# A change to a kernel

A Trainium2 kernel in raw Bass for eight cores. Each change is traced through the code before it is run; then its result is given, and at the end why.

## The inputs

From the reference program:

~~~python
D_MODEL = 1024
BATCH = 8
SEQ = 2048
DEPTH = 1
CHUNK = 64
D_RNN = D_MODEL // 2
RNN_BLOCKS = 8
RNN_BLOCK_W = D_RNN // RNN_BLOCKS
RNN_CONV_W = 4
RG_C = 8.0
ATT_HEAD_DIM = 64
D_ATT = D_MODEL // 2
N_ATT_HEADS = D_ATT // ATT_HEAD_DIM
LOOKBACK = 8
BAND = (LOOKBACK + 1) * CHUNK
REL_CLIP = 128
D_MIX = D_RNN + D_ATT
D_IN = 2 * D_RNN + 3 * D_ATT
D_FF = 2816
FFN_CONV_W = 3
EPS = 1e-6
ADA_SCALE = 0.5
NEG_INF = -1e30
kernel_name = "hybrid_rglru_chunkattn_convffn_adaln"
def setup_inputs(seed: int = 0) -> dict:
    key = jax.random.key(seed)
    ks = jax.random.split(key, 24)
    f32 = jnp.float32
    nrm = lambda k, shape, s: jax.random.normal(k, shape, f32) * s
    u = jax.random.uniform(ks[12], (DEPTH, D_RNN), f32, 0.9, 0.999)
    return {
        "x": nrm(ks[0], (BATCH, SEQ, D_MODEL), 1.0),
        "c": nrm(ks[1], (BATCH, D_MODEL), 1.0),
        "ada_w": nrm(ks[2], (DEPTH, D_MODEL, 6 * D_MODEL), ADA_SCALE * D_MODEL ** -0.5),
        "ada_b": nrm(ks[3], (DEPTH, 6 * D_MODEL), 0.02),
        "norm1_g": 1.0 + nrm(ks[4], (DEPTH, D_MODEL), 0.02),
        "w_in": nrm(ks[5], (DEPTH, D_MODEL, D_IN), D_MODEL ** -0.5),
        "rnn_conv_w": nrm(ks[6], (DEPTH, RNN_CONV_W, D_RNN), RNN_CONV_W ** -0.5),
        "rnn_conv_b": nrm(ks[7], (DEPTH, D_RNN), 0.02),
        "rg_wa": nrm(ks[8], (DEPTH, RNN_BLOCKS, RNN_BLOCK_W, RNN_BLOCK_W), RNN_BLOCK_W ** -0.5),
        "rg_ba": nrm(ks[9], (DEPTH, D_RNN), 0.02),
        "rg_wx": nrm(ks[10], (DEPTH, RNN_BLOCKS, RNN_BLOCK_W, RNN_BLOCK_W), RNN_BLOCK_W ** -0.5),
        "rg_bx": nrm(ks[11], (DEPTH, D_RNN), 0.02),
        "rg_lambda": jnp.log(u) - jnp.log1p(-u),
        "rel_bias": nrm(ks[13], (DEPTH, N_ATT_HEADS, 2 * REL_CLIP + 1), 0.5),
        "w_out": nrm(ks[14], (DEPTH, D_MIX, D_MODEL), D_MIX ** -0.5),
        "norm2_g": 1.0 + nrm(ks[15], (DEPTH, D_MODEL), 0.02),
        "w_up": nrm(ks[16], (DEPTH, D_MODEL, 2 * D_FF), D_MODEL ** -0.5),
        "ffn_conv_w": nrm(ks[17], (DEPTH, FFN_CONV_W, 2 * D_FF), FFN_CONV_W ** -0.5),
        "ffn_conv_b": nrm(ks[18], (DEPTH, 2 * D_FF), 0.02),
        "w_down": nrm(ks[19], (DEPTH, D_FF, D_MODEL), D_FF ** -0.5),
        "final_g": 1.0 + nrm(ks[20], (D_MODEL,), 0.02),
    }
~~~

## The kernel

This version passes the check below. Parts that the changes do not touch are left out, as marked.

~~~python
import contextlib
import numpy as np
import concourse.bass as bass
import concourse.mybir as mybir
from concourse.bass_utils import run_bass_kernel_spmd
F32 = mybir.dt.float32
BF16 = mybir.dt.bfloat16
ALU = mybir.AluOpType
AF = mybir.ActivationFunctionType
S = 2048
D = 1024
NCORE = 8
DFF = 2816
NFC = DFF // 128
EPS = 1e-6
NU = 4
B0 = 16512
SB_END = 229344
LAG = 3
TR = {0: (0, 1), 1: (0, 3), 2: (0, 5), 3: (0, 7), 4: (0, 7), 5: (2, 7), 6: (4, 7), 7: (6, 7)}
INP = [(p, mc, t) for p in (0, 1) for t in range(4) for mc in range(4)]
INP += [(p, mc, t) for p in (2, 3) for mc in range(4) for t in range(4)]
INP += [(4, t16, t16 // 4) for t16 in range(16)]
N_IN = len(INP)
def evicted_by_act(n):
    p = INP[n][0]
    if p == 0:
        return n % 2 == 0
    if p == 1:
        return True
    return n % 4 != 3
EV_A = list(np.cumsum([evicted_by_act(n) for n in range(N_IN)]))
EV_V = list(np.cumsum([not evicted_by_act(n) for n in range(N_IN)]))
def mixed_order():
    out, ia, ib, piece = [], 0, 0, 4
    while ia < 40 or ib < 48:
        if ia < 40 and (ib == 48 or ia * 48 <= ib * 36):
            out.append(("R", ia // 10, ia % 10))
            ia += 1
        else:
            out.append(("I", 32 + ib, 0))
            ib += 1
# ... lines 43 to 46 left out
MIX = mixed_order()
def att_steps():
    out = []
    for c in range(4):
        for qt in range(4):
            js = [4] + [j for j in (0, 1, 2, 3, 5, 6, 7) if 4 * qt - 4 + j >= 0]
            for idx, j in enumerate(js):
                tlo, thi = TR[j]
                out.append(dict(c=c, qt=qt, u=c * 4 + qt, gkb=4 * qt - 4 + j, tlo=tlo, nco=(thi - tlo + 1) * 64,
                                q0=qt * 512 + tlo * 64, d0=(tlo - 2 * j + 8) * 64, first=idx == 0, last=idx == len(js) - 1))
    return out
ATT = att_steps()
N_ATT = len(ATT)
def build_program():
    nc = bass.Bass("TRN2", target_bir_lowering=False)
    def din(name, shape):
        return nc.dram_tensor(name, list(shape), F32, kind="ExternalInput").ap()
    xT = din("xT", [D, S])
    cT = din("cT", [128, 8])
    ada_w = din("ada_w", [D, 6 * D])
    ada_bT = din("ada_bT", [128, 48])
    n1g = din("n1g", [128, 8])
    n2g = din("n2g", [128, 8])
    nfg = din("nfg", [128, 8])
    w_in = din("w_in", [D, 2560])
    cw = din("cw", [128, 16])
# ... lines 73 to 85 left out
    x2d = nc.dram_tensor("x2d", [D, S], F32, kind="Internal").ap()
    outT = nc.dram_tensor("outT", [D, S], F32, kind="ExternalOutput").ap()
    ada_v = ada_w.rearrange("(kc p) n -> p kc n", p=128)
    win_v = w_in.rearrange("(kc p) n -> p kc n", p=128)
    wout_v = w_out.rearrange("(kc p) n -> p kc n", p=128)
    off = [B0]
    def alloc(name, shape, dt, at=None):
        nbytes = int(np.prod(shape[1:])) * (4 if dt == F32 else 2)
        if at is None:
            at = off[0]
            off[0] += (nbytes + 31) // 32 * 32
            assert off[0] <= SB_END, (name, off[0])
        return nc.alloc_sbuf_tensor_at(name, list(shape), dt, offset=at)
    prm = alloc("prm", [128, 576], F32)
    pc = [0]
    def pslot(n):
        pc[0] += n
        assert pc[0] <= 576
        return prm[:, pc[0] - n:pc[0]]
    p_c, p_adab, p_mod = pslot(8), pslot(48), pslot(48)
    p_n1g, p_n2g, p_nfg = pslot(8), pslot(8), pslot(8)
    p_gm1, p_gm2 = pslot(8), pslot(8)
    p_cw, p_cb, p_ba, p_bx, p_lam, p_cl = pslot(16), pslot(4), pslot(4), pslot(4), pslot(4), pslot(4)
    p_tmp, p_fcw, p_fcb = pslot(8), pslot(132), pslot(44)
    sh1, sc1, g1m = p_mod[:, 0:8], p_mod[:, 8:16], p_mod[:, 16:24]
    sh2, sc2, g2m = p_mod[:, 24:32], p_mod[:, 32:40], p_mod[:, 40:48]
    ones_bf = alloc("ones_bf", [128, 128], BF16)
    LOW0 = off[0]
    c_bf = alloc("c_bf", [128, 8], BF16)
    ident_bf = alloc("ident_bf", [128, 128], BF16)
    wabd = alloc("wabd", [128, 512], BF16)
    wxbd = alloc("wxbd", [128, 512], BF16)
    Etab = alloc("Etab", [128, 8, 640], BF16)
    STAGE0 = off[0]
    xfull = alloc("xfull", [128, 8, 2048], F32)
    xrp = alloc("xrp", [128, 4, 2056], BF16, at=STAGE0)
    gg = alloc("gg", [128, 4, 2048], BF16, at=STAGE0 + 16448)
    qs = alloc("qs", [128, 4, 2048], BF16, at=STAGE0 + 16448 + 16384)
    ks = alloc("ks", [128, 4, 2048], BF16, at=STAGE0 + 16448 + 32768)
    off[0] = STAGE0 + 16448 + 49152
    hy = alloc("hy", [128, 8, 2048], BF16)
    vt = alloc("vt", [128, 16, 512], BF16)
    TMP0 = off[0]
    t_acc = alloc("t_acc", [128, 1024], F32)
    t_xcb = [alloc("t_xcb%d" % i, [128, 1024], BF16) for i in range(2)]
    t_A = [alloc("t_A%d" % i, [128, 1024], F32) for i in range(2)]
    t_B = [alloc("t_B%d" % i, [128, 1024], F32) for i in range(2)]
    t_C = [alloc("t_C%d" % i, [128, 1024], F32) for i in range(2)]
    rstd = alloc("rstd", [128, 2048], F32, at=TMP0)
    sqb = [alloc("sqb%d" % i, [128, 2048], BF16, at=TMP0 + 8192 + 4096 * i) for i in range(2)]
    wring = [alloc("wring%d" % i, [128, 8, 512], BF16) for i in range(3)]
    pbuf = [alloc("pbuf%d" % i, [128, 2, 512], BF16) for i in range(4)]
    rden = alloc("rden", [128, 512], F32, at=TMP0)
    aring = [alloc("aring%d" % i, [128, 8, 512], BF16) for i in range(2)]
    h2 = alloc("h2", [128, 8, 2048], BF16, at=STAGE0 + 32832)
    x2t = [alloc("x2t%d" % i, [128, 8, 512], F32, at=STAGE0 + 98368 + 16384 * i) for i in range(3)]
    sq2 = [alloc("sq2_%d" % i, [128, 512], BF16, at=STAGE0 + 65600 + 1024 * i) for i in range(2)]
    rstd2 = [alloc("rstd2_%d" % i, [128, 512], F32, at=STAGE0 + 65600 + 2048 + 2048 * i) for i in range(2)]
    ntmp = [alloc("ntmp%d" % i, [128, 512], F32, at=STAGE0 + 65600 + 6144 + 2048 * i) for i in range(4)]
    uring = [alloc("uring%d" % i, [128, 8, 256], BF16, at=LOW0 + 4096 * i) for i in range(NU)]
    gbuf = alloc("gbuf", [128, NFC, 2048], BF16, at=STAGE0 + 65600)
    CA0 = STAGE0 + 65600 + 90112
    ca0 = [[alloc("ca0_%d%d" % (i, k), [128, 1024], F32, at=CA0 + 4096 * (2 * i + k)) for k in range(2)] for i in range(2)]
    ca1 = [alloc("ca1_%d" % k, [128, 1024], F32, at=CA0 + 4096 * (4 + k)) for k in range(2)]
    WD1 = LOW0 + 4096 * NU
    WD2 = CA0 + 24576
    assert WD2 == STAGE0 + 180288 and WD2 + 3 * 5632 <= SB_END and WD1 + 5 * 5632 <= STAGE0 + 32832
    wdt = [alloc("wdt%d" % m, [128, NFC, 128], BF16, at=WD2 + 5632 * m if m < 3 else WD1 + 5632 * (m - 3)) for m in range(8)]
    x2f = [alloc("x2f%d" % i, [128, 8, 512], F32, at=STAGE0 + 32832 + 16384 * i) for i in range(2)]
    sq3 = [alloc("sq3_%d" % i, [128, 512], BF16, at=LOW0 + 1024 * i) for i in range(2)]
    rstd3 = [alloc("rstd3_%d" % i, [128, 512], F32, at=LOW0 + 2048 + 2048 * i) for i in range(2)]
    psum = nc.alloc_psum_tensor("psum", [128, 4096], F32)
    psv = psum.rearrange("p (b n) -> p b n", n=512)
    def bank(i, n=512, c0=0):
        return psum[:, i * 512 + c0:i * 512 + c0 + n]
    def banks2(i):
        return psum[:, i * 512:i * 512 + 1024]
    stack = contextlib.ExitStack()
    def sem(name):
        return stack.enter_context(nc.semaphore("s_" + name))
    prm_in, wg_in, tab_in = sem("prm_in"), sem("wg_in"), sem("tab_in")
    x_in = [sem("x_in%d" % i) for i in range(8)]
    w_in_s = [sem("w_in%d" % i) for i in range(3)]
    a_in = [sem("a_in%d" % i) for i in range(2)]
    x2_in = [sem("x2_in%d" % i) for i in range(3)]
    x2_st = [sem("x2_st%d" % i) for i in range(4)]
    u_in = [sem("u_in%d" % i) for i in range(NU)]
    wd_in = [sem("wd_in%d" % i) for i in range(8)]
    xf_in = [[sem("xf_in%d_%d" % (i, k)) for k in range(2)] for i in range(2)]
    out_st = [sem("out_st%d" % i) for i in range(2)]
    cst, c_rdy, gate_rdy, mod_v, gm1_r, xn = (sem(n) for n in ("cst", "c_rdy", "gate_rdy", "mod_v", "gm1_r", "xn"))
    a_pre, sq1, rs1, h1 = (sem(n) for n in ("a_pre", "sq1", "rs1", "h1"))
    n1_mm, mod_mm, in_mm, in_a, in_v = (sem(n) for n in ("n1_mm", "mod_mm", "in_mm", "in_a", "in_v"))
    cv_a, cv_v, xc, rg_mm, rg_t, rg_i, rg_a, rg_sq = (sem(n) for n in ("cv_a", "cv_v", "xc", "rg_mm", "rg_t", "rg_i", "rg_a", "rg_sq"))
    gx, rb, hs, a2, yr = (sem(n) for n in ("gx", "rb", "hs", "a2", "yr"))
    etm, qk_mm, ex, pv_mm, rd, ya = (sem(n) for n in ("etm", "qk_mm", "ex", "pv_mm", "rd", "ya"))
    gm2_r, out_mm, x2v, sq2s, n2_mm, rs2, nt, h2s = (
        sem(n) for n in ("gm2_r", "out_mm", "x2v", "sq2s", "n2_mm", "rs2", "nt", "h2s"))
    up_mm, ci, cm1, cm, si, gmul = (sem(n) for n in ("up_mm", "ci", "cm1", "cm", "si", "gmul"))
    dn_mm, dv, fsq, f_mm, rsf, fsc_v, fsc_a, fsc_p = (
        sem(n) for n in ("dn_mm", "dv", "fsq", "f_mm", "rsf", "fsc_v", "fsc_a", "fsc_p"))
    NP = [(kind, i) for kind, n in (("ada", 4), ("win", 5), ("wout", 2)) for i in range(n)]
    piece_no = {k: n for n, k in enumerate(NP)}
    piece_src = {"ada": ada_v, "win": win_v, "wout": wout_v}
    def w_slot(kind, i):
        n = piece_no[kind, i]
        return n % 3, 16 * (n // 3 + 1)
    def w_free(pe_side, n):
        kind, i = NP[n - 3]
        if kind == "ada":
            pe_side.wait_ge(mod_mm, i + 1)
        else:
            pe_side.wait_ge(in_mm, 16 * (i + 1))
    def sp_program(h):
        for dst, src in ((p_c, cT), (p_adab, ada_bT), (p_n1g, n1g), (p_cw, cw), (p_cb, cb), (p_ba, rba), (p_bx, rbx),
                         (p_lam, rlam), (p_n2g, n2g), (p_nfg, nfg), (p_fcw, fcw), (p_fcb, fcb)):
            h.dma_start(out=dst, in_=src[:, :]).then_inc(prm_in, 16)
        for kc in range(8):
            h.dma_start(out=xfull[:, kc, :], in_=xT[kc * 128:(kc + 1) * 128, :]).then_inc(x_in[kc], 16)
        h.wait_ge(pv_mm, N_ATT)
        h.wait_ge(ya, 16)
        h.wait_ge(yr, 8)
        def load_x(t):
            for m in range(8):
                h.dma_start(out=x2t[t % 3][:, m, :], in_=xT[m * 128:(m + 1) * 128, t * 512:(t + 1) * 512]).then_inc(x2_in[t % 3], 16)
        for t in range(3):
            load_x(t)
        for t in range(4):
            for m in range(8):
                h.wait_ge(x2v, 8 * t + m + 1)
                h.dma_start(out=x2d[m * 128:(m + 1) * 128, t * 512:(t + 1) * 512], in_=x2t[t % 3][:, m, :]).then_inc(x2_st[t], 16)
            if t == 0:
                h.wait_ge(nt, 8)
                h.wait_ge(x2_st[0], 128)
                load_x(3)
        def load_x2(t):
            h.wait_ge(x2_st[t], 128)
            for m in range(8):
                h.dma_start(out=x2f[t % 2][:, m, :], in_=x2d[m * 128:(m + 1) * 128, t * 512:(t + 1) * 512]).then_inc(xf_in[t % 2][m // 4], 16)
        h.wait_ge(up_mm, 8 * NFC)
        load_x2(0)
        load_x2(1)
        for t in range(4):
            for m in range(8):
                if m % 4 == 3:
                    h.wait_ge(fsc_p, 2 * t + m // 4 + 1)
                else:
                    h.wait_ge(fsc_v, 6 * t + m - m // 4 + 1)
                h.dma_start(out=outT[m * 128:(m + 1) * 128, t * 512:(t + 1) * 512], in_=x2f[t % 2][:, m, :]).then_inc(out_st[t % 2], 16)
# ... lines 235 to 239 left out
    def pool_program(h):
        issued = [0]
        def issue_pieces(upto):
            while issued[0] < min(upto, len(NP)):
                n = issued[0]
                if n >= 3:
                    w_free(h, n)
                kind, i = NP[n]
                h.dma_start(out=wring[n % 3][:], in_=piece_src[kind][:, :, i * 512:(i + 1) * 512]).then_inc(w_in_s[n % 3], 16)
                issued[0] += 1
        def issue_a(i):
            if i >= 6:
                h.wait_ge(mod_mm, i - 1)
            else:
                h.wait_ge(h1, 16)
            h.dma_start(out=aring[i % 2][:], in_=ada_v[:, :, i * 512:(i + 1) * 512]).then_inc(a_in[i % 2], 16)
# ... lines 256 to 260 left out
        issue_a(5)
        h.dma_start(out=ident_bf[:], in_=ident[:, :]).then_inc(tab_in, 16)
        h.dma_start(out=Etab[:], in_=tbias.rearrange("h p n -> p h n")).then_inc(tab_in, 16)
        for what, j, k in MIX:
            if what == "R" and k in (2, 5):
# ... lines 266 to 268 left out
                if c >= 2:
                    h.wait_ge(hs, c if hf == 0 else c - 1)
                    h.wait_ge(yr, c - 1)
                h.tensor_tensor(t_B[hf][:], t_A[hf][:], t_A[hf][:], ALU.mult).then_inc(a2, 1)
            elif what == "R" and k in (8, 9):
                hf = k - 8
                c = 2 * j + hf
# ... lines 276 to 278 left out
                g = gg[:, j, hf * 1024:(hf + 1) * 1024]
                h.tensor_tensor(g, g, t_B[hf][:], ALU.mult).then_inc(yr, 1)
            elif what == "M" and j + 2 < 12:
                issue_a(j + 2)
            elif what == "I" and j in (48, 64):
                issue_pieces(issued[0] + 1)
        h.wait_ge(pv_mm, N_ATT)
        un = [0]
        def issue_u(upto):
            while un[0] < min(upto, NFC):
                n = un[0]
                if n >= NU:
                    h.wait_ge(up_mm, 8 * (n - NU + 1))
                h.dma_start(out=uring[n % NU][:].rearrange("p k n -> p (k n)"), in_=wup[n]).then_inc(u_in[n % NU], 16)
                un[0] += 1
        def issue_d(m):
            h.dma_start(out=wdt[m][:].rearrange("p k n -> p (k n)"), in_=wdn[m]).then_inc(wd_in[m], 16)
        issue_u(NU)
        for t in range(4):
            for m in range(8):
                i = 8 * t + m
                if m == 0:
                    h.wait_ge(rs2, 2 * t + 2)
                if i >= 4:
                    h.wait_ge(h2s, i - 3)
                h.wait_ge(x2v, i + 1)
                h.tensor_tensor(ntmp[i % 4][:], x2t[t % 3][:, m, :], rstd2[t % 2][:], ALU.mult).then_inc(nt, 1)
            if t == 2:
                for m in range(3):
                    issue_d(m)
        def gate(f, half):
            k = 2 * f + half
            h.wait_ge(si, k + 1)
            h.wait_ge(cm, 4 * f + 2 + half + 1)
            if f == 0 and half == 0:
                h.wait_ge(h2s, 32)
                for t in range(4):
                    h.wait_ge(x2_st[t], 128)
            h.tensor_tensor(gbuf[:, f, half * 1024:(half + 1) * 1024], ca0[f % 2][half][:], ca1[half][:], ALU.mult).then_inc(gmul, 1)
        h.wait_ge(out_mm, 32)
        for f in range(NFC):
            gate(f, 0)
# ... lines 321 to 324 left out
        for t in range(4):
            for m in (3, 7):
                h.wait_ge(fsc_a, 2 * t + m // 4 + 1)
                h.wait_ge(rsf, 2 * t + 2)
                x = x2f[t % 2][:, m, :]
                h.tensor_tensor(x, x, rstd3[t % 2][:], ALU.mult).then_inc(fsc_p, 1)
    def pe_program(h):
        h.wait_ge(cst, 1)
        def mod_piece(i, slot, ready, landed, at):
            h.wait_ge(landed, at)
            if i >= 1:
                h.wait_ge(mod_v, i)
            for jj in range(4):
                j = i * 4 + jj
                for kc in range(8):
                    ins = h.matmul(bank(3, 1, j), slot[:, kc, jj * 128:(jj + 1) * 128], c_bf[:, kc:kc + 1], start=kc == 0, stop=kc == 7)
            ins.then_inc(mod_mm, 1)
# ... lines 342 to 372 left out
        for what, j, k in MIX:
# ... lines 374 to 397 left out
        h.wait_ge(rg_i, 8)
        h.wait_ge(tab_in, 32)
        h.wait_ge(etm, 16)
        def scores(k):
            g = ATT[k]
            c, nco, sb = g["c"], g["nco"], 4 * (k % 2)
            if k >= 2:
                h.wait_ge(ex, k - 1)
            for e in range(2):
                pr = slice(e * 64, (e + 1) * 64)
                h.matmul(bank(sb + e, nco), ks[pr, c, g["gkb"] * 128:(g["gkb"] + 1) * 128], qs[pr, c, g["q0"]:g["q0"] + nco], start=True, stop=False)
            for e in range(2):
                ins = h.matmul(bank(sb + e, nco), ident_bf[:], Etab[:, 2 * c + e, g["d0"]:g["d0"] + nco], start=False, stop=True)
            ins.then_inc(qk_mm, 1)
        def values(k):
            g = ATT[k]
            c, nco, u = g["c"], g["nco"], g["u"]
            ob, db = (2, 3) if u % 2 == 0 else (6, 7)
            h.wait_ge(ex, k + 1)
            if g["first"] and u >= 2:
                h.wait_ge(ya, u - 1)
            c0 = g["tlo"] * 64
            for e in range(2):
                pr = slice(e * 64, (e + 1) * 64)
                hh = 2 * c + e
                h.matmul(psum[pr, ob * 512 + c0:ob * 512 + c0 + nco], vt[:, g["gkb"], hh * 64:(hh + 1) * 64], pbuf[k % 4][:, e, 0:nco],
                         start=g["first"], stop=g["last"])
            for e in range(2):
                pr = slice(e * 64, (e + 1) * 64)
                ins = h.matmul(psum[pr, db * 512 + c0:db * 512 + c0 + nco], ones_bf[:, 0:64], pbuf[k % 4][:, e, 0:nco],
                               start=g["first"], stop=g["last"])
            ins.then_inc(pv_mm, 1)
        for k in range(N_ATT + LAG):
            if k < N_ATT:
                scores(k)
            if k >= LAG:
                values(k - LAG)
        h.wait_ge(ya, 16)
        h.wait_ge(yr, 8)
        def n2_sum(i):
            t, m = i // 8, i % 8
            h.wait_ge(sq2s, i + 1)
            if m == 0 and t >= 2:
                h.wait_ge(rs2, 2 * (t - 2) + 1)
            h.matmul(bank(6 + t % 2), ones_bf[:], sq2[i % 2][:], start=m == 0, stop=m == 7).then_inc(n2_mm, 1)
        for i in range(2):
            slot, at = w_slot("wout", i)
            h.wait_ge(w_in_s[slot], at)
        for t in range(4):
            for m in range(8):
                g = t * 8 + m
                slot, at = w_slot("wout", m // 4)
                mo = (m % 4) * 128
                if g >= 6:
                    h.wait_ge(x2v, g - 5)
                for kc in range(8):
                    y = gg[:, kc, t * 512:(t + 1) * 512] if kc < 4 else hy[:, kc, t * 512:(t + 1) * 512]
                    ins = h.matmul(bank(g % 6), wring[slot][:, kc, mo:mo + 128], y, start=kc == 0, stop=kc == 7)
                ins.then_inc(out_mm, 1)
                if g >= 2:
                    n2_sum(g - 2)
        def up_tile(f, part, t):
            for kc in range(8):
                ins = h.matmul(bank(4 * part + t), uring[f % NU][:, kc, part * 128:(part + 1) * 128], h2[:, kc, t * 512:(t + 1) * 512],
                               start=kc == 0, stop=kc == 7)
            ins.then_inc(up_mm, 1)
        h.wait_ge(u_in[0], 16)
        for part in range(2):
            for t in range(3):
                if part == 0 and t == 0:
                    h.wait_ge(h2s, 8)
                    h.wait_ge(x2v, 31)
                elif part == 0 and t == 1:
                    h.wait_ge(h2s, 16)
                    h.wait_ge(x2v, 32)
                elif part == 0:
                    h.wait_ge(h2s, 24)
                up_tile(0, part, t)
            if part == 0:
                n2_sum(30)
                n2_sum(31)
        h.wait_ge(h2s, 32)
        up_tile(0, 0, 3)
        up_tile(0, 1, 3)
        for f in range(1, NFC):
            h.wait_ge(u_in[f % NU], 16 * (f // NU + 1))
            for part in range(2):
                h.wait_ge(cm, 4 * (f - 1) + 2 * part + 2)
                for t in range(4):
                    up_tile(f, part, t)
        def last_sum(i):
            t, m = i // 8, i % 8
            h.wait_ge(fsq, i + 1)
            if m == 0 and t >= 2:
                h.wait_ge(rsf, 2 * (t - 2) + 1)
            h.matmul(bank(6 + t % 2), ones_bf[:], sq3[i % 2][:], start=m == 0, stop=m == 7).then_inc(f_mm, 1)
        def down_part(dg, ka, kb):
            t, m = dg // 8, dg % 8
            for kc in range(ka, kb):
                ins = h.matmul(bank(dg % 6), wdt[m][:, kc, :], gbuf[:, kc, t * 512:(t + 1) * 512], start=kc == 0, stop=kc == NFC - 1)
            if kb == NFC:
                ins.then_inc(dn_mm, 1)
# ... lines 500 to 520 left out
    def act_program(h):
        h.wait_ge(prm_in, 192)
        h.activation(p_tmp, p_c, AF.Tanh, scale=0.5).then_inc(a_pre, 1)
        h.activation(p_cl, p_lam, AF.Exp, scale=-1.0).then_inc(a_pre, 1)
        h.wait_ge(a_pre, 2)
        h.activation(p_cl, p_cl, AF.Ln, bias=1.0).then_inc(a_pre, 1)
        for kc in range(8):
            h.wait_ge(x_in[kc], 16)
            if kc >= 2:
                h.wait_ge(n1_mm, kc - 1)
            h.activation(sqb[kc % 2][:], xfull[:, kc, :], AF.Square).then_inc(sq1, 1)
        h.wait_ge(n1_mm, 8)
        h.activation(rstd[:], psum[:, 2048:4096], AF.Ln, bias=EPS, scale=1.0 / D).then_inc(rs1, 1)
        h.wait_ge(rs1, 1)
        h.activation(rstd[:], rstd[:], AF.Exp, scale=-0.5).then_inc(rs1, 1)
        for hf in range(2):
            hs_ = slice(hf * 1024, (hf + 1) * 1024)
            for kc in range(8):
                h.wait_ge(xn, 8 * hf + kc + 1)
                if hf == 0 and kc == 0:
                    h.wait_ge(mod_v, 4)
                h.activation(hy[:, kc, hs_], xfull[:, kc, hs_], AF.Identity, bias=sh1[:, kc:kc + 1]).then_inc(h1, 1)
        def in_evict(n):
            if not evicted_by_act(n):
                return
            p, mc, t = INP[n]
            h.wait_ge(in_mm, n + 1)
            if n == 0:
                h.wait_ge(h1, 16)
            cs = slice(t * 512, (t + 1) * 512)
            if p == 0:
                h.activation(xrp[:, mc, 8 + t * 512:8 + (t + 1) * 512], bank(n % 3), AF.Copy).then_inc(in_a, 1)
            elif p == 1:
                h.activation(gg[:, mc, cs], bank(n % 3), AF.Gelu_apprx_tanh).then_inc(in_a, 1)
            elif p == 2:
                h.activation(qs[:, mc, cs], bank(n % 3), AF.Copy, scale=0.125).then_inc(in_a, 1)
            elif p == 3:
                h.activation(ks[:, mc, cs], bank(n % 3), AF.Copy).then_inc(in_a, 1)
            else:
                h.activation(vt[:, mc, :], bank(n % 3), AF.Copy).then_inc(in_a, 1)
        for n in range(32):
            in_evict(n)
        for what, j, k in MIX:
            if what == "I":
                in_evict(j)
            elif what == "R" and k in (0, 3):
# ... lines 567 to 569 left out
                if c == 0:
                    h.wait_ge(in_a, int(EV_A[15]))
                    h.wait_ge(in_v, int(EV_V[15]))
                    h.wait_ge(cst, 5)
                else:
                    h.wait_ge(xc, c)
                h.activation(t_acc[:], xrp[:, j, c0:c0 + 1024], AF.Identity, bias=p_cb[:, j:j + 1],
                             scale=p_cw[:, j * 4 + 3:j * 4 + 4]).then_inc(cv_a, 1)
            elif what == "R" and k in (1, 4):
                hf = k // 4
                c = 2 * j + hf
# ... lines 581 to 585 left out
                h.wait_ge(rg_mm, 2 * c + 1)
                h.activation(t_A[hf][:], banks2(4), AF.Tanh, bias=p_ba[:, j:j + 1], scale=0.5).then_inc(rg_t, 1)
                h.wait_ge(rg_mm, 2 * c + 2)
                h.activation(t_C[hf][:], banks2(6), AF.Tanh, bias=p_bx[:, j:j + 1], scale=0.5).then_inc(rg_i, 1)
                h.wait_ge(rg_t, c + 1)
                h.activation(t_A[hf][:], t_A[hf][:], AF.Exp, bias=p_cl[:, j:j + 1], scale=p_cl[:, j:j + 1]).then_inc(rg_a, 1)
            elif what == "R" and k == 6:
                for hf in range(2):
                    h.wait_ge(a2, 2 * j + hf + 1)
                    h.activation(t_B[hf][:], t_B[hf][:], AF.Sqrt, bias=0.25, scale=-0.25).then_inc(rg_sq, 1)
        for k in range(N_ATT):
            nco, sb = ATT[k]["nco"], 4 * (k % 2)
            h.wait_ge(qk_mm, k + 1)
            if k >= 4:
                h.wait_ge(pv_mm, k - 3)
            h.activation(pbuf[k % 4][:, :, 0:nco], psv[:, sb:sb + 2, 0:nco], AF.Exp).then_inc(ex, 1)
        for t in range(4):
            for m in range(8):
                i = 8 * t + m
                h.wait_ge(x2v, i + 1)
                if i >= 2:
                    h.wait_ge(n2_mm, i - 1)
                h.activation(sq2[i % 2][:], x2t[t % 3][:, m, :], AF.Square).then_inc(sq2s, 1)
            h.wait_ge(n2_mm, 8 * t + 8)
            if t >= 2:
                h.wait_ge(nt, 8 * (t - 1))
            h.activation(rstd2[t % 2][:], bank(6 + t % 2), AF.Ln, bias=EPS, scale=1.0 / D).then_inc(rs2, 1)
            h.wait_ge(rs2, 2 * t + 1)
            h.activation(rstd2[t % 2][:], rstd2[t % 2][:], AF.Exp, scale=-0.5).then_inc(rs2, 1)
            for m in range(8):
                i = 8 * t + m
                if i == 0:
                    h.wait_ge(gm2_r, 1)
                h.wait_ge(nt, i + 1)
                h.activation(h2[:, m, t * 512:(t + 1) * 512], ntmp[i % 4][:], AF.Identity, bias=sh2[:, m:m + 1],
                             scale=p_gm2[:, m:m + 1]).then_inc(h2s, 1)
        def conv_first(f, part, half):
            cidx = part * NFC + f
            ca = ca0[f % 2][half] if part == 0 else ca1[half]
            b0 = 4 * part + 2 * half
            if f == 0:
                h.wait_ge(up_mm, (2, 7, 5, 8)[2 * part + half])
            else:
                h.wait_ge(up_mm, 8 * f + 4 * part + 2 * half + 2)
            if part == 0 and f >= 2:
                h.wait_ge(gmul, 2 * (f - 2) + half + 1)
            elif part == 1 and f >= 1:
                h.wait_ge(gmul, 2 * (f - 1) + half + 1)
            h.activation(ca[:], banks2(b0), AF.Identity, bias=p_fcb[:, cidx:cidx + 1], scale=p_fcw[:, cidx * 3 + 2:cidx * 3 + 3]).then_inc(ci, 1)
        def silu(f, half):
            h.wait_ge(cm, 4 * f + half + 1)
            h.activation(ca0[f % 2][half][:], ca0[f % 2][half][:], AF.Silu).then_inc(si, 1)
# ... lines 638 to 644 left out
        for t in range(4):
            for m in range(8):
                i = 8 * t + m
                h.wait_ge(dv, i + 1)
                if i >= 2:
                    h.wait_ge(f_mm, i - 1)
                h.activation(sq3[i % 2][:], x2f[t % 2][:, m, :], AF.Square).then_inc(fsq, 1)
            h.wait_ge(f_mm, 8 * t + 8)
            if t >= 2:
                h.wait_ge(fsc_v, 6 * (t - 1))
                h.wait_ge(fsc_p, 2 * (t - 1))
            h.activation(rstd3[t % 2][:], bank(6 + t % 2), AF.Ln, bias=EPS, scale=1.0 / D).then_inc(rsf, 1)
            h.wait_ge(rsf, 2 * t + 1)
            h.activation(rstd3[t % 2][:], rstd3[t % 2][:], AF.Exp, scale=-0.5).then_inc(rsf, 1)
            for m in (3, 7):
                x = x2f[t % 2][:, m, :]
                h.activation(x, x, AF.Copy, scale=p_nfg[:, m:m + 1]).then_inc(fsc_a, 1)
    def dve_program(h):
        h.memset(ones_bf[:], 1.0).then_inc(cst, 1)
        h.wait_ge(prm_in, 192)
        h.wait_ge(a_pre, 1)
        h.scalar_tensor_tensor(p_tmp, p_tmp, 1.0, p_c, ALU.add, ALU.mult).then_inc(c_rdy, 1)
        h.wait_ge(c_rdy, 1)
        h.tensor_scalar(c_bf[:], p_tmp, 0.5, None, ALU.mult).then_inc(c_rdy, 1)
        h.wait_ge(a_pre, 3)
        h.tensor_scalar(p_cl, p_cl, -4.0, None, ALU.mult).then_inc(gate_rdy, 1)
        h.tensor_scalar(p_ba, p_ba, 0.5, None, ALU.mult).then_inc(gate_rdy, 1)
        h.tensor_scalar(p_bx, p_bx, 0.5, None, ALU.mult).then_inc(gate_rdy, 1)
        def mod_add(i):
            h.wait_ge(mod_mm, i + 1)
            h.tensor_tensor(p_mod[:, i * 4:(i + 1) * 4], bank(3, 4, i * 4), p_adab[:, i * 4:(i + 1) * 4], ALU.add).then_inc(mod_v, 1)
        for i in range(4):
            mod_add(i)
        h.wait_ge(mod_v, 4)
        h.scalar_tensor_tensor(p_gm1, sc1, 1.0, p_n1g, ALU.add, ALU.mult).then_inc(gm1_r, 1)
        h.wait_ge(gm1_r, 1)
        h.wait_ge(rs1, 2)
        for hf in range(2):
            hs_ = slice(hf * 1024, (hf + 1) * 1024)
            for kc in range(8):
                h.scalar_tensor_tensor(xfull[:, kc, hs_], xfull[:, kc, hs_], p_gm1[:, kc:kc + 1], rstd[:, hs_], ALU.mult, ALU.mult).then_inc(xn, 1)
        h.wait_ge(h1, 16)
        for j in range(4):
            h.memset(xrp[:, j, 0:8], 0.0).then_inc(cst, 1)
        def in_evict(n):
            if evicted_by_act(n):
                return
            p, mc, t = INP[n]
            h.wait_ge(in_mm, n + 1)
            cs = slice(t * 512, (t + 1) * 512)
            if p == 0:
                h.tensor_copy(xrp[:, mc, 8 + t * 512:8 + (t + 1) * 512], bank(n % 3)).then_inc(in_v, 1)
            elif p == 2:
                h.tensor_scalar(qs[:, mc, cs], bank(n % 3), 0.125, None, ALU.mult).then_inc(in_v, 1)
            elif p == 3:
                h.tensor_copy(ks[:, mc, cs], bank(n % 3)).then_inc(in_v, 1)
            else:
                h.tensor_copy(vt[:, mc, :], bank(n % 3)).then_inc(in_v, 1)
        for n in range(32):
            in_evict(n)
        for what, j, k in MIX:
            if what == "I":
                in_evict(j)
            elif what == "M":
                mod_add(j)
            elif k in (0, 3):
                hf = k // 3
                c = 2 * j + hf
                if c == 0:
                    h.wait_ge(in_a, int(EV_A[15]))
                    h.wait_ge(in_v, int(EV_V[15]))
                    h.wait_ge(cst, 5)
                h.wait_ge(cv_a, c + 1)
                if c >= 2:
                    h.wait_ge(rg_mm, 2 * c - 2)
                for kk in range(3):
# ... lines 721 to 723 left out
                    if kk < 2:
                        if kk == 1:
                            h.wait_ge(cv_v, 2 * c + 1)
                        h.scalar_tensor_tensor(t_acc[:], src, wk, t_acc[:], ALU.mult, ALU.add).then_inc(cv_v, 1)
                    else:
                        h.wait_ge(cv_v, 2 * c + 2)
                        h.scalar_tensor_tensor(t_xcb[hf][:], src, wk, t_acc[:], ALU.mult, ALU.add).then_inc(xc, 1)
            elif k in (2, 5):
                hf = k // 5
                c = 2 * j + hf
                h.wait_ge(rg_i, c + 1)
                h.wait_ge(xc, c + 1)
                h.scalar_tensor_tensor(t_C[hf][:], t_C[hf][:], 1.0, t_xcb[hf][:], ALU.add, ALU.mult).then_inc(gx, 1)
            elif k in (7, 8):
                hf = k - 7
                c = 2 * j + hf
                h.wait_ge(rg_sq, c + 1)
                h.wait_ge(gx, c + 1)
                h.tensor_tensor(t_C[hf][:], t_C[hf][:], t_B[hf][:], ALU.mult).then_inc(rb, 1)
                h.wait_ge(rb, c + 1)
                h.wait_ge(rg_a, c + 1)
                h.wait_ge(a2, c + 1)
                if hf == 1:
                    h.wait_ge(hs, c)
                init = 0.0 if hf == 0 else t_B[0][:, 1023:1024]
                h.tensor_tensor_scan(t_B[hf][:], t_A[hf][:], t_C[hf][:], init, ALU.mult, ALU.add).then_inc(hs, 1)
        h.wait_ge(tab_in, 32)
        for hh in range(8):
            h.memset(Etab[0:64, hh, 576:640], -30000.0).then_inc(etm, 1)
            h.memset(Etab[64:128, hh, 0:64], -30000.0).then_inc(etm, 1)
        for k in range(N_ATT):
            g = ATT[k]
            if g["last"]:
                u, c, qt = g["u"], g["c"], g["qt"]
                ob, db = (2, 3) if u % 2 == 0 else (6, 7)
                h.wait_ge(pv_mm, k + 1)
                if u >= 1:
                    h.wait_ge(ya, u)
                h.reciprocal(rden[:], bank(db)).then_inc(rd, 1)
                h.wait_ge(rd, u + 1)
                h.tensor_tensor(hy[:, 4 + c, qt * 512:(qt + 1) * 512], bank(ob), rden[:], ALU.mult).then_inc(ya, 1)
        h.wait_ge(mod_v, 12)
        h.scalar_tensor_tensor(p_gm2, sc2, 1.0, p_n2g, ALU.add, ALU.mult).then_inc(gm2_r, 1)
        for t in range(4):
            for m in range(8):
                g = t * 8 + m
                x = x2t[t % 3][:, m, :]
                h.wait_ge(out_mm, g + 1)
                if m == 0:
                    h.wait_ge(x2_in[t % 3], 128 * (t // 3 + 1))
                h.scalar_tensor_tensor(x, bank(g % 6), g1m[:, m:m + 1], x, ALU.mult, ALU.add).then_inc(x2v, 1)
        def conv(f, part, half):
            cidx = part * NFC + f
            n = 4 * f + 2 * part + half
            ca = ca0[f % 2][half] if part == 0 else ca1[half]
            w0 = p_fcw[:, cidx * 3 + 0:cidx * 3 + 1]
            w1 = p_fcw[:, cidx * 3 + 1:cidx * 3 + 2]
            b = 2048 * part + 1024 * half
            a1, a0 = (1, 2) if half == 0 else (0, 0)
            h.wait_ge(ci, n + 1)
            h.scalar_tensor_tensor(ca[:, a1:1024], psum[:, b + a1 - 1:b + 1023], w1, ca[:, a1:1024], ALU.mult, ALU.add).then_inc(cm1, 1)
            h.wait_ge(cm1, n + 1)
            h.scalar_tensor_tensor(ca[:, a0:1024], psum[:, b + a0 - 2:b + 1022], w0, ca[:, a0:1024], ALU.mult, ALU.add).then_inc(cm, 1)
        for f in range(NFC):
            for part in range(2):
                for half in range(2):
                    conv(f, part, half)
        def last_scale(t):
            h.wait_ge(rsf, 2 * t + 2)
            h.wait_ge(dv, 8 * t + 8)
            for m in range(8):
                if m % 4 != 3:
                    x = x2f[t % 2][:, m, :]
                    h.scalar_tensor_tensor(x, x, p_nfg[:, m:m + 1], rstd3[t % 2][:], ALU.mult, ALU.mult).then_inc(fsc_v, 1)
        for t in range(4):
            for m in range(8):
# ... lines 800 to 802 left out
                if m % 4 == 0:
                    h.wait_ge(xf_in[t % 2][m // 4], 64 * (t // 2 + 1))
                h.scalar_tensor_tensor(x, bank(dg % 6), g2m[:, m:m + 1], x, ALU.mult, ALU.add).then_inc(dv, 1)
                if t >= 1 and m == 3:
                    last_scale(t - 1)
# ... lines 808 to 816 left out
def _fm(v):
    v = np.asarray(v, np.float32)
    return np.ascontiguousarray(v.reshape(-1, 128).T)
def prep_inputs(b, x, c, ada_w, ada_b, norm1_g, w_in, rnn_conv_w, rnn_conv_b, rg_wa, rg_ba, rg_wx, rg_bx,
                rg_lambda, rel_bias, w_out, norm2_g, w_up, ffn_conv_w, ffn_conv_b, w_down, final_g, shared):
    m = dict(shared)
    m["xT"] = np.ascontiguousarray(np.asarray(x[b], np.float32).T)
    m["cT"] = _fm(c[b])
    return m
# ... lines 826 to 838 left out
    def bd(w):
        w = np.asarray(w, f)
        o = np.zeros((128, 4, 128), f)
        for j in range(4):
            o[0:64, j, 0:64] = w[2 * j]
            o[64:128, j, 64:128] = w[2 * j + 1]
        return np.ascontiguousarray(o.reshape(128, 512))
# ... lines 846 to 864 left out
_NC_CACHE = {}
# ... lines 866 to 882 left out
~~~

## The check

Each version is built for the chip and then run in the instruction-level simulator with its race detector on. The run must end, and the outputs must be finite and agree with the reference within bounds. A version can fail by a data race, a semaphore race, a deadlock, NaN or inf, wrong values, a read of memory that it has not written, or a refusal by the build. The simulator fills memory that was never written with NaN and refuses most reads of bytes that still belong to an earlier tile.

## Change 1, to the kernel above

~~~diff
--- before.py
+++ after.py
@@ -57,6 +57,7 @@
     return out
 ATT = att_steps()
 N_ATT = len(ATT)
+XB = (1, 2, 0, 1)
 def build_program():
     nc = bass.Bass("TRN2", target_bir_lowering=False)
     def din(name, shape):
@@ -135,13 +136,14 @@
     sqb = [alloc("sqb%d" % i, [128, 2048], BF16, at=TMP0 + 8192 + 4096 * i) for i in range(2)]
     wring = [alloc("wring%d" % i, [128, 8, 512], BF16) for i in range(3)]
     pbuf = [alloc("pbuf%d" % i, [128, 2, 512], BF16) for i in range(4)]
-    rden = alloc("rden", [128, 512], F32, at=TMP0)
+    RD0 = off[0]
+    rden = alloc("rden", [128, 512], F32, at=RD0)
     aring = [alloc("aring%d" % i, [128, 8, 512], BF16) for i in range(2)]
     h2 = alloc("h2", [128, 8, 2048], BF16, at=STAGE0 + 32832)
     x2t = [alloc("x2t%d" % i, [128, 8, 512], F32, at=STAGE0 + 98368 + 16384 * i) for i in range(3)]
-    sq2 = [alloc("sq2_%d" % i, [128, 512], BF16, at=STAGE0 + 65600 + 1024 * i) for i in range(2)]
-    rstd2 = [alloc("rstd2_%d" % i, [128, 512], F32, at=STAGE0 + 65600 + 2048 + 2048 * i) for i in range(2)]
-    ntmp = [alloc("ntmp%d" % i, [128, 512], F32, at=STAGE0 + 65600 + 6144 + 2048 * i) for i in range(4)]
+    sq2 = [alloc("sq2_%d" % i, [128, 512], BF16, at=STAGE0 + 65600 + 1024 * i) for i in range(4)]
+    rstd2 = [alloc("rstd2_%d" % i, [128, 512], F32, at=STAGE0 + 65600 + 4096 + 2048 * i) for i in range(2)]
+    ntmp = [alloc("ntmp%d" % i, [128, 512], F32, at=STAGE0 + 65600 + 8192 + 2048 * i) for i in range(4)]
     uring = [alloc("uring%d" % i, [128, 8, 256], BF16, at=LOW0 + 4096 * i) for i in range(NU)]
     gbuf = alloc("gbuf", [128, NFC, 2048], BF16, at=STAGE0 + 65600)
     CA0 = STAGE0 + 65600 + 90112
@@ -179,8 +181,8 @@
     cv_a, cv_v, xc, rg_mm, rg_t, rg_i, rg_a, rg_sq = (sem(n) for n in ("cv_a", "cv_v", "xc", "rg_mm", "rg_t", "rg_i", "rg_a", "rg_sq"))
     gx, rb, hs, a2, yr = (sem(n) for n in ("gx", "rb", "hs", "a2", "yr"))
     etm, qk_mm, ex, pv_mm, rd, ya = (sem(n) for n in ("etm", "qk_mm", "ex", "pv_mm", "rd", "ya"))
-    gm2_r, out_mm, x2v, sq2s, n2_mm, rs2, nt, h2s = (
-        sem(n) for n in ("gm2_r", "out_mm", "x2v", "sq2s", "n2_mm", "rs2", "nt", "h2s"))
+    gm2_r, out_mm, x2v, sq2s, n2_mm, rs2, nt, ntv, h2s = (
+        sem(n) for n in ("gm2_r", "out_mm", "x2v", "sq2s", "n2_mm", "rs2", "nt", "ntv", "h2s"))
     up_mm, ci, cm1, cm, si, gmul = (sem(n) for n in ("up_mm", "ci", "cm1", "cm", "si", "gmul"))
     dn_mm, dv, fsq, f_mm, rsf, fsc_v, fsc_a, fsc_p = (
         sem(n) for n in ("dn_mm", "dv", "fsq", "f_mm", "rsf", "fsc_v", "fsc_a", "fsc_p"))
@@ -202,18 +204,18 @@
             h.dma_start(out=dst, in_=src[:, :]).then_inc(prm_in, 16)
         for kc in range(8):
             h.dma_start(out=xfull[:, kc, :], in_=xT[kc * 128:(kc + 1) * 128, :]).then_inc(x_in[kc], 16)
-        h.wait_ge(pv_mm, N_ATT)
-        h.wait_ge(ya, 16)
         h.wait_ge(yr, 8)
         def load_x(t):
             for m in range(8):
-                h.dma_start(out=x2t[t % 3][:, m, :], in_=xT[m * 128:(m + 1) * 128, t * 512:(t + 1) * 512]).then_inc(x2_in[t % 3], 16)
-        for t in range(3):
-            load_x(t)
+                h.dma_start(out=x2t[XB[t]][:, m, :], in_=xT[m * 128:(m + 1) * 128, t * 512:(t + 1) * 512]).then_inc(x2_in[XB[t]], 16)
+        load_x(0)
+        load_x(1)
+        h.wait_ge(pv_mm, N_ATT)
+        load_x(2)
         for t in range(4):
             for m in range(8):
                 h.wait_ge(x2v, 8 * t + m + 1)
-                h.dma_start(out=x2d[m * 128:(m + 1) * 128, t * 512:(t + 1) * 512], in_=x2t[t % 3][:, m, :]).then_inc(x2_st[t], 16)
+                h.dma_start(out=x2d[m * 128:(m + 1) * 128, t * 512:(t + 1) * 512], in_=x2t[XB[t]][:, m, :]).then_inc(x2_st[t], 16)
             if t == 0:
                 h.wait_ge(nt, 8)
                 h.wait_ge(x2_st[0], 128)
@@ -297,12 +299,14 @@
         for t in range(4):
             for m in range(8):
                 i = 8 * t + m
+                if t == 3 and m % 2 == 1:
+                    continue
                 if m == 0:
                     h.wait_ge(rs2, 2 * t + 2)
                 if i >= 4:
                     h.wait_ge(h2s, i - 3)
                 h.wait_ge(x2v, i + 1)
-                h.tensor_tensor(ntmp[i % 4][:], x2t[t % 3][:, m, :], rstd2[t % 2][:], ALU.mult).then_inc(nt, 1)
+                h.tensor_tensor(ntmp[i % 4][:], x2t[XB[t]][:, m, :], rstd2[t % 2][:], ALU.mult).then_inc(nt, 1)
             if t == 2:
                 for m in range(3):
                     issue_d(m)
@@ -454,8 +458,8 @@
                     y = gg[:, kc, t * 512:(t + 1) * 512] if kc < 4 else hy[:, kc, t * 512:(t + 1) * 512]
                     ins = h.matmul(bank(g % 6), wring[slot][:, kc, mo:mo + 128], y, start=kc == 0, stop=kc == 7)
                 ins.then_inc(out_mm, 1)
-                if g >= 2:
-                    n2_sum(g - 2)
+                if g >= 3:
+                    n2_sum(g - 3)
         def up_tile(f, part, t):
             for kc in range(8):
                 ins = h.matmul(bank(4 * part + t), uring[f % NU][:, kc, part * 128:(part + 1) * 128], h2[:, kc, t * 512:(t + 1) * 512],
@@ -473,9 +477,9 @@
                 elif part == 0:
                     h.wait_ge(h2s, 24)
                 up_tile(0, part, t)
-            if part == 0:
-                n2_sum(30)
-                n2_sum(31)
+                if part == 0 and t == 0:
+                    for i in range(29, 32):
+                        n2_sum(i)
         h.wait_ge(h2s, 32)
         up_tile(0, 0, 3)
         up_tile(0, 1, 3)
@@ -599,26 +603,42 @@
             if k >= 4:
                 h.wait_ge(pv_mm, k - 3)
             h.activation(pbuf[k % 4][:, :, 0:nco], psv[:, sb:sb + 2, 0:nco], AF.Exp).then_inc(ex, 1)
-        for t in range(4):
-            for m in range(8):
-                i = 8 * t + m
-                h.wait_ge(x2v, i + 1)
-                if i >= 2:
-                    h.wait_ge(n2_mm, i - 1)
-                h.activation(sq2[i % 2][:], x2t[t % 3][:, m, :], AF.Square).then_inc(sq2s, 1)
+        def square2(i):
+            t, m = i // 8, i % 8
+            h.wait_ge(x2v, i + 1)
+            if i >= 4:
+                h.wait_ge(n2_mm, i - 3)
+            h.activation(sq2[i % 4][:], x2t[XB[t]][:, m, :], AF.Square).then_inc(sq2s, 1)
+        def root2(t):
             h.wait_ge(n2_mm, 8 * t + 8)
             if t >= 2:
                 h.wait_ge(nt, 8 * (t - 1))
             h.activation(rstd2[t % 2][:], bank(6 + t % 2), AF.Ln, bias=EPS, scale=1.0 / D).then_inc(rs2, 1)
             h.wait_ge(rs2, 2 * t + 1)
             h.activation(rstd2[t % 2][:], rstd2[t % 2][:], AF.Exp, scale=-0.5).then_inc(rs2, 1)
-            for m in range(8):
-                i = 8 * t + m
-                if i == 0:
-                    h.wait_ge(gm2_r, 1)
+        def shift2(i):
+            t, m = i // 8, i % 8
+            if i == 0:
+                h.wait_ge(gm2_r, 1)
+            if i < 24:
                 h.wait_ge(nt, i + 1)
-                h.activation(h2[:, m, t * 512:(t + 1) * 512], ntmp[i % 4][:], AF.Identity, bias=sh2[:, m:m + 1],
-                             scale=p_gm2[:, m:m + 1]).then_inc(h2s, 1)
+            elif m % 2 == 0:
+                h.wait_ge(nt, 24 + m // 2 + 1)
+            else:
+                h.wait_ge(ntv, m // 2 + 1)
+            h.activation(h2[:, m, t * 512:(t + 1) * 512], ntmp[i % 4][:], AF.Identity, bias=sh2[:, m:m + 1],
+                         scale=p_gm2[:, m:m + 1]).then_inc(h2s, 1)
+        for i in range(32):
+            square2(i)
+            if i >= 11:
+                if i % 8 == 3:
+                    root2(i // 8 - 1)
+                shift2(i - 11)
+        for i in range(21, 24):
+            shift2(i)
+        root2(3)
+        for i in range(24, 32):
+            shift2(i)
         def conv_first(f, part, half):
             cidx = part * NFC + f
             ca = ca0[f % 2][half] if part == 0 else ca1[half]
@@ -703,6 +723,11 @@
         for n in range(32):
             in_evict(n)
         for what, j, k in MIX:
+            if what == "R" and j == 3 and k == 0:
+                h.wait_ge(tab_in, 32)
+                for hh in range(8):
+                    h.memset(Etab[0:64, hh, 576:640], -30000.0).then_inc(etm, 1)
+                    h.memset(Etab[64:128, hh, 0:64], -30000.0).then_inc(etm, 1)
             if what == "I":
                 in_evict(j)
             elif what == "M":
@@ -747,10 +772,6 @@
                     h.wait_ge(hs, c)
                 init = 0.0 if hf == 0 else t_B[0][:, 1023:1024]
                 h.tensor_tensor_scan(t_B[hf][:], t_A[hf][:], t_C[hf][:], init, ALU.mult, ALU.add).then_inc(hs, 1)
-        h.wait_ge(tab_in, 32)
-        for hh in range(8):
-            h.memset(Etab[0:64, hh, 576:640], -30000.0).then_inc(etm, 1)
-            h.memset(Etab[64:128, hh, 0:64], -30000.0).then_inc(etm, 1)
         for k in range(N_ATT):
             g = ATT[k]
             if g["last"]:
@@ -767,11 +788,16 @@
         for t in range(4):
             for m in range(8):
                 g = t * 8 + m
-                x = x2t[t % 3][:, m, :]
+                x = x2t[XB[t]][:, m, :]
                 h.wait_ge(out_mm, g + 1)
                 if m == 0:
-                    h.wait_ge(x2_in[t % 3], 128 * (t // 3 + 1))
+                    h.wait_ge(x2_in[XB[t]], 128 * (t // 3 + 1))
                 h.scalar_tensor_tensor(x, bank(g % 6), g1m[:, m:m + 1], x, ALU.mult, ALU.add).then_inc(x2v, 1)
+        h.wait_ge(rs2, 8)
+        h.wait_ge(x2v, 32)
+        for m in (1, 3, 5, 7):
+            h.wait_ge(h2s, 24 + m - 3)
+            h.tensor_tensor(ntmp[m % 4][:], x2t[XB[3]][:, m, :], rstd2[1][:], ALU.mult).then_inc(ntv, 1)
         def conv(f, part, half):
             cidx = part * NFC + f
             n = 4 * f + 2 * part + half
~~~

### Trace

1. The diff in order:
- `XB = (1, 2, 0, 1)` is added: time tile to `x2t` slot.
- `rden` moves from `TMP0` to `RD0 = off[0]`. `sq2` grows from 2 to 4 slots, and `rstd2` and `ntmp` each shift up by 2048 bytes.
- Semaphore `ntv` is added.
- SP: `load_x(0)` and `load_x(1)` need only `yr` 8, `load_x(2)` also needs `pv_mm`; the `ya` wait goes. Indices become `XB[t]`.
- Pool: at t == 3 odd m are skipped.
- PE: `n2_sum` lags by 3, and 29..31 follow `up_tile(0, 0, 0)`.
- ACT: squares, roots and shifts are interleaved, with `sq2[i % 4]`.
- DVE: Etab memsets move to R, j=3, k=0; `XB` indices; four `ntmp` products with `ntv`.

2. Layout, relative to STAGE0. `hy` is 65600..98368, `vt` 98368..114752, `t_acc`/`t_xcb`/`t_A` 114752..131136, `t_B`/`t_C` 131136..147520, `wring` to 172096, `pbuf` to 180288, `aring` from 180288. So `RD0` is 180288, and `rden` shares the first 2048 bytes of `aring[0]`. Is `aring[0]` still live? Its last piece is 10. DVE runs `mod_add(j)` in MIX, each waiting `mod_mm` j+1, so DVE has seen those reads end before the first `reciprocal`. `wdt[0]` also starts at 180288; its DMA issues after Pool saw `x2v` 24, which needs `out_mm`, which PE issues after `h.wait_ge(ya, 16)`. Both sides close.

3. New norm buffers. `sq2` is 65600..69696, `rstd2` 69696..73792, `ntmp` 73792..81984. `hy[:, 4]` begins at 65600 + 16384 = 81984, so the attention half is untouched.

4. Early loads. `load_x(0)` fills `x2t[1]` (`t_acc`, `t_xcb`, `t_A`) and `load_x(1)` fills `x2t[2]` (`t_B`, `t_C`). Is every reader done at `yr` 8? The last scan waits `rb`, `rg_a`, `a2`; `gx` waits `rg_i`, which waits `rg_mm`; the last `yr` product reads `t_B[1]`. The waits in front of that product (276 to 278) are left out, but the diff does not alter them. `rden` has left this range, so dropping `ya` costs nothing there. `load_x(2)` fills `vt` after `pv_mm` N_ATT, the last read of `vt`. The reload, `load_x(3)` into `x2t[1]`, follows `nt` 8 and `x2_st[0]` 128. The counts agree: `x2_in[1]` reaches 128 for t=0 and 256 for t=3, with slots 2 and 0 at 128 once each.

5. Etab memsets. They wait `tab_in` 32; those DMAs are issued before Pool's MIX, after `issue_a(5)`, so no cycle forms. PE still waits `etm` 16. Closed.

6. The `ntv` products. m=1 uses `ntmp[1]`, previously i=21, and waits `h2s` 22. m=3 uses slot 3, previously 23, waits 24. m=5 waits 26 and m=7 waits 28, each the shift that frees the slot. Pool's even entries i=24, 26, 28, 30 make `nt` 25..28, matching `24 + m // 2 + 1`; the odd ones match `ntv` 1..4. DVE waits `rs2` 8 and `x2v` 32 before reading `rstd2[1]` and `x2t[1]`. `gate(0, 0)` waits `h2s` 32, which covers these reads before `gbuf` overwrites them.

7. Can the ACT interleave hang? At i=11 `root2(0)` needs `n2_mm` 8; `n2_sum(7)` is issued at g=10, and square 11 needs `out_mm` 12 and the same `n2_mm` 8. At i=27 `root2(2)` needs `n2_mm` 24, from g=26, and `nt` 8. `root2(3)` needs `n2_mm` 32, issued after `up_tile(0, 0, 0)`, which waits `h2s` 8 and `x2v` 31; both come before. Shifts 21..23 precede `root2(3)`, so `h2s` 24 does not depend on later PE work. No cycle.

8. PSUM there. `up_tile(0, 0, 0)` writes bank 0, last used by g=30, and `x2v` 31 frees it. Sums 29..31 go to bank 7. `up_tile(0, 1, 2)` writes bank 6 after `h2s` 24, which follows `root2(2)`'s read. Bank 7 follows `h2s` 32. Clean.

9. The `sq2` ring, writer against reader. The ACT writer is `h.activation(sq2[i % 4][:], x2t[XB[t]][:, m, :], AF.Square)`, guarded by `n2_mm` i-3, so sum i-4 is done. The reader is `h.matmul(bank(6 + t % 2), ones_bf[:], sq2[i % 2][:], ...)`. Does the diff alter that line? The PE hunks touch only the call sites: the `g >= 3` lines and the block after `up_tile`. The body of `n2_sum` stays at `i % 2`.

10. By hand. Squares 0, 1, 2, 3 write slots 0, 1, 2, 3; square 4 writes slot 0. Sums 0 and 1 read slots 0 and 1 rightly. Sum 2 reads slot 0, which holds square 0 until square 4 comes; sum 3 reads slot 1. Slots 2 and 3 are never read.

11. Is sum 2 ordered with square 4? Sum 2 waits only `sq2s` 3 and is issued at g=5, after output group 5. Square 4 waits `x2v` 5, which needs `out_mm` 5 (g=4), and `n2_mm` 1, which is sum 0. Neither wait passes through sum 2 (`n2_mm` 3), and sum 2 does not wait for square 4 (`sq2s` 5). So ACT's write and PE's read of `sq2[0]` are unordered. The same holds for sum 3 and square 5 on slot 1, and recurs in every group of four, through i=31 (slot 1 read, slot 3 written). The Trainium skill's architecture page calls the engines independent processors ordered only through semaphores, so queue position gives nothing between ACT and PE.

12. The values are spoiled as well. The sum of squares for t=0 counts square 0 or square 4 in place of square 2, and never includes squares 2, 3, 6 and 7. Each is the size of its neighbours, so `rstd2` stays finite but wrong by some percent.

13. Weighing. Layout, loads, `ntv`, memsets, PSUM and waits all close. The one fault is the stale `sq2[i % 2]` in `n2_sum`: an unordered read and write between ACT and PE on every schedule, first at sum 2 against square 4, with finite wrong sums behind it. The race detector should report it before outputs are compared, so a data race is forecast, with wrong values the alternative.

Verdict before the run: it fails with a data race (chance of passing: 3 in 100).

### Result

The version failed with a data race.

~~~text
RaceCondition: Single-core race (core 0)
WRITE(sq2_0_83) without proper synchronization with prior op READ(sq2_0_83) which is PE instruction #2035, but this WRITE is only synchronized with PE instructions through #2025.
Prior Instruction I-3306 :  PE Matmult out=[dt.float32@psum_set+3072:[[4096, 128], [1, 512]]] in=[dt.bfloat16@sq2_0_83_set:[[512, 128], [1, 512]], dt.bfloat16@ones_bf_44_set:[[128, 128], [1, 128]]] start_tensor_calc=False stop_tensor_calc=False tile_size=(128, 128) tile_position=(0, 0)  update:S[s_n2_mm]++1
Current Instruction I-6511 : ACT Activation out=[dt.bfloat16@sq2_0_83_set:[[512, 128], [1, 512]]] in=[dt.float32@x2t1_81_set+2048:[[4096, 128], [1, 512]], 0, 1, 0] func=ActivationFunctionType.Square  update:S[s_sq2s]++1
~~~

## Trying a fix

Steps 9 to 11 found this fault. PE #2035 is sum 2, reading `sq2_0` into bank 6 (3072); the ACT write is square 4 (`x2t1` at 2048, m=4), ordered only through PE #2025. The reader must use the ring of four that `sq2` now has.

~~~diff
--- before.py
+++ after.py
@@ -444,5 +444,5 @@
             if m == 0 and t >= 2:
                 h.wait_ge(rs2, 2 * (t - 2) + 1)
-            h.matmul(bank(6 + t % 2), ones_bf[:], sq2[i % 2][:], start=m == 0, stop=m == 7).then_inc(n2_mm, 1)
+            h.matmul(bank(6 + t % 2), ones_bf[:], sq2[i % 4][:], start=m == 0, stop=m == 7).then_inc(n2_mm, 1)
         for i in range(2):
             slot, at = w_slot("wout", i)
~~~

Sum i then reads what square i wrote, after `sq2s` i+1, and square i+4 waits `n2_mm` i+1, which is that same sum. All four slots end below `rstd2`, and `h2s` 32 follows sum 31 before `gbuf` overwrites them. No count or wait changes. The left-over risk is a second race behind the first, most likely in the early loads or the `ntv` products; their waits close in the printed code, but for the early loads' left-out waits, which the diff does not alter. Chance of passing: 93 in 100.

The patched version passed the check.

The run confirms the one-line patch: the race is gone, nothing behind it fails the check, and the outputs agree with the reference; the patched version was not run on a chip. It cures the fault, with no wait added, and gives up neither the ring of four nor the lag of three. The forecast's early loads and `ntv` products ran clean too, though no run tested them alone. The printed code shows no other `sq2` reader to mend.

## Why change 1 failed

The deciding rule is that a wait frees a slot only if it covers the slot's last reader. It comes from the code. Before the change a ring of two was guarded by `n2_mm` i-1, that is sum i-2, the last reader of the same slot. The looser wait on sum i-4 is right only if the reader counts by four as well.

A chip would be harmed: sums 2 and 3 use the wrong squares whatever the timing (not run).

The trace in hindsight. Steps 9 to 11 decided it: the unchanged reader index, the slots by hand, then the unordered pair.

Step 11 overstates one thing: the race "recurs in every group of four, through i=31". The last overwrites of slots 0 and 1 are squares 28 and 29, racing with sums 26 and 27. Sums 30 and 31 have no later square to race with; they only read the wrong slots.

The patched version's pass bears out, in the simulator, the layout, `ntv`, early load and PSUM conclusions of steps 2 to 8. Step 4 leaned partly on left-out waits that the diff does not alter. Step 12's "wrong by some percent" was not measured.

To carry over. When a ring between two engines grows, check that every reader's slot index uses the new modulus, including readers in functions the diff leaves untouched: a reader left on the old modulus takes wrong data even if the writer's wait stays strict. If that wait is loosened too, check that it still covers the last reader of each slot.
